# A change to a kernel

A Trainium2 kernel in Tile. Each change is traced through the code before it is run; then its result is given, and at the end why.

## The inputs

From the reference program:

~~~python
D_MODEL = 1024
BATCH = 1
SEQ = 1024
DEPTH = 2
DEC_BATCH = 8
DEC_SEQ = 1
PAST_LEN = 8192
PAGE_SIZE = 128
N_MIXERS = 2
EXPAND = 2
D_INNER = EXPAND * D_MODEL
A_EXPAND_RATIO = 128
A_HEADS = D_MODEL // A_EXPAND_RATIO
A_DK = A_EXPAND_RATIO
A_DV = D_INNER // A_HEADS
A_CHUNK = 64
B_CHUNK = 128
B_GROUPS = 8
B_DG = D_INNER // B_GROUPS
PLE_DIM = 256
N_A = (DEPTH + 1) // 2
N_B = DEPTH // 2
EPS = 1e-6
kernel_name = "hgrn2_chunkmlp_hybrid_step"
_drawn_inputs = setup_inputs
def setup_inputs(seed: int = 0) -> dict:
    key = jax.random.key(seed)
    ks = jax.random.split(key, 24)
    nrm = jax.random.normal
    f32 = jnp.float32
    return {
        "x_prompt": nrm(ks[0], (BATCH, SEQ, D_MODEL), f32),
        "x_sample": nrm(ks[1], (DEC_BATCH, DEC_SEQ, D_MODEL), f32),
        "state_hgrn": nrm(ks[2], (N_A, DEC_BATCH, A_HEADS, A_DK, A_DV), f32),
        "p_prompt": nrm(ks[3], (DEPTH, BATCH, SEQ, PLE_DIM), f32),
        "p_sample": nrm(ks[4], (DEPTH, DEC_BATCH, DEC_SEQ, PLE_DIM), f32),
        "norm_mix": 1.0 + 0.05 * nrm(ks[5], (DEPTH, D_MODEL), f32),
        "w_in_a": nrm(ks[6], (N_A, D_MODEL, 3 * D_INNER), f32) * D_MODEL ** -0.5,
        "lb_logits": nrm(ks[7], (N_A, A_HEADS * A_DK), f32),
        "gnorm_a": 1.0 + 0.05 * nrm(ks[8], (N_A, A_DV), f32),
        "w_out_a": nrm(ks[9], (N_A, D_INNER, D_MODEL), f32) * D_INNER ** -0.5,
        "w_in_b": nrm(ks[10], (N_B, D_MODEL, 3 * D_INNER), f32) * D_MODEL ** -0.5,
        "ln_v_g": 1.0 + 0.05 * nrm(ks[11], (N_B, D_INNER), f32),
        "ln_v_b": 0.02 * nrm(ks[12], (N_B, D_INNER), f32),
        "w_spatial": nrm(ks[13], (N_B, B_GROUPS, B_CHUNK, B_CHUNK), f32) * B_CHUNK ** -0.5,
        "b_spatial": 1.0 + 0.1 * nrm(ks[14], (N_B, B_GROUPS, B_CHUNK), f32),
        "w_out_b": nrm(ks[15], (N_B, D_INNER, D_MODEL), f32) * D_INNER ** -0.5,
        "norm_ple": 1.0 + 0.05 * nrm(ks[16], (DEPTH, D_MODEL), f32),
        "w_ple_gate": nrm(ks[17], (DEPTH, D_MODEL, D_MODEL), f32) * D_MODEL ** -0.5,
        "w_ple_proj": nrm(ks[18], (DEPTH, PLE_DIM, D_MODEL), f32) * PLE_DIM ** -0.5,
        "norm_final": 1.0 + 0.05 * nrm(ks[19], (D_MODEL,), f32),
    }
def setup_inputs(seed=0):
    import zlib
    import numpy as np
    out = dict(_drawn_inputs(seed))
    spreads = {}
    factors = {'ln_v_b': 2.907, 'norm_ple': 5.219}
    for name, (base, spread) in spreads.items():
        noise = np.random.default_rng([zlib.crc32(name.encode()), seed]).standard_normal(out[name].shape)
        drawn = base * np.exp(spread * noise) if base else spread * noise
        out[name] = __import__('jax').numpy.asarray(drawn.astype(out[name].dtype))
    for name, factor in factors.items():
        out[name] = (out[name] * factor).astype(out[name].dtype)
    return out
~~~

## The kernel

This version passes the check below. Parts that the changes do not touch are left out, as marked.

~~~python
import itertools
from contextlib import ExitStack
import concourse.bass as bass
import concourse.tile as tile
from concourse import mybir
from concourse._compat import with_exitstack
F32 = mybir.dt.float32
F32R = mybir.dt.float32r
I32 = mybir.dt.int32
U8 = mybir.dt.uint8
AF = mybir.ActivationFunctionType
ALU = mybir.AluOpType
PSUM = bass.MemoryType.PSUM
DRAM = bass.MemoryType.DRAM
P = 128
D = 1024
KT = D // P
SEQ = 1024
NS = 8
T = SEQ + NS
DI = 2048
MI = DI // P
NH = 8
DV = 256
PD = 256
EPS = 1e-6
CLAMP = 2.0 ** -26
# ... lines 28 to 33 stand in the diff
DL = 4
KB = 1
SDEL = ((6, 3), (6, 2), (4, 2))
NDEL = (((1, 2), (1, 3), (2, 2)), ((2, 2), (2, 4), (3, 3)))
OFF = (0, 384, 768)
W = (384, 384, 264)
NT = (3, 3, 2)
CH = (0, 1, 2)
class Ticks:
    def __init__(self):
        self.now = 0
        self.procs = []
    def spawn(self, gen, delay=0):
        self.procs.append([self.now + delay, None, gen])
    def tick(self):
        self.now += 1
        for p in list(self.procs):
            self._run(p)
    def _run(self, p):
        while p in self.procs and self.now >= p[0] and (p[1] is None or p[1]()):
# ... lines 54 to 65 left out
def trunk_kernel(ctx, tc, xT, st, pT, nrm, wina, lbl, gna, wouta, winb, lng, lnb, lngr, lnbr,
# ... lines 67 to 69 left out
    V, A, G, PE = nc.vector, nc.scalar, nc.gpsimd, nc.tensor
    ctx.enter_context(tc.manual_schedule(engines={mybir.EngineType.PE}))
    tk = Ticks()
    def pool(stack, name, bufs=1, **kw):
        return stack.enter_context(tc.tile_pool(name=name, bufs=bufs, reuse_waits="tile", **kw))
    cp = pool(ctx, "const")
    dram = ctx.enter_context(tc.tile_pool(name="dram", bufs=1, space=DRAM))
    wp = pool(ctx, "wts", 2)
    pp = pool(ctx, "psum", space=PSUM)
# ... lines 79 to 83 left out
    g32 = cp.tile([P, 5, KT], F32, name="g32")
    ozd = [dram.tile([P, MI, W[c]], F32, name=f"ozd{c}") for c in CH]
    ppd = [[dram.tile([P, T], F32, name=f"ppd{l}_{m}") for m in range(KT)] for l in range(2)]
    with ExitStack() as s:
        zp = pool(s, "warm")
        zps = pool(s, "warm_ps", space=PSUM)
        zf = zp.tile([P, 512], F32, name="zf")
        V.memset(zf, 0.0)
        zr = zp.tile([P, 512], F32R, name="zr")
        V.tensor_copy(zr, zf)
# ... lines 94 to 115 stand in the diff
    ws, nst = [None], [0]
    def split_weights(src, width, names, pl):
        hi = pl.tile([P, width], F32R, name=names[0], **names[2])
        lo = pl.tile([P, width], F32R, name=names[1], **names[2])
        A.copy(hi, src)
        V.tensor_tensor(lo, src, hi.bitcast(F32), ALU.subtract)
        return hi, lo
    PLAIN = ("whi", "wlo", {})
    SUMS = ("shi", "slo", dict(bufs=4))
    staged = {}
    def fetch_weights(n):
        src = wsrc[order[n][0]]
        for i in order[n][1:]:
            src = src[i]
        staged[n] = wp.tile([P, 1024], F32, name="wstg")
        nc.sync.dma_start(staged[n], src)
# ... lines 132 to 153 stand in the diff
        G.tensor_tensor(t, a21, a22, ALU.add)
        s1 = split_weights(t, 512, SUMS, ws[0])
        G.tensor_tensor(t, t, a11, ALU.subtract)
        s2 = split_weights(t, 512, SUMS, ws[0])
        t3 = ws[0].tile([P, 512], F32, name="ssum", bufs=2)
        G.tensor_tensor(t3, a11, a21, ALU.subtract)
        s3 = split_weights(t3, 512, SUMS, ws[0])
        G.tensor_tensor(t, a12, t, ALU.subtract)
        s4 = split_weights(t, 512, SUMS, ws[0])
        w1 = split_weights(a[1], 1024, PLAIN, wp)
        return w0, w1, (s1, s2, s3, s4)
    taken = [0]
    def take(*key):
        n = taken[0]
        assert order[n] == key, (order[n], key)
        load(n)
        load(n + 1, key[0] == "b")
        taken[0] += 1
        return loaded[n]
    last, rest = {}, {}
    def split(hi, lo, src, eng=V):
        last["split"] = A.copy(hi, src)
        last["lo"] = eng.tensor_tensor(lo, src, hi.bitcast(F32), ALU.subtract)
    def mm3(ps, wh, wl, xh, xl, first, last, more=False):
        PE.matmul(ps, wh, xh, start=first, stop=False, skip_group_check=more)
        PE.matmul(ps, wh, xl, start=False, stop=False, skip_group_check=more)
        PE.matmul(ps, wl, xh, start=False, stop=last, skip_group_check=more)
    def blk(t, j):
        return t[:, j * P:(j + 1) * P]
# ... lines 183 to 186 left out
    def drain(fill=None, per=0):
# ... lines 188 to 195 left out
    def accum_sq(sp, ssq, src, first, last, w, eng=G):
        if first:
            A.activation(ssq, src, AF.Square)
            return
        sq = sp.tile([P, 384], F32, name="sql", bufs=1) if last else sp.tile([P, 384], F32, name="tmp", bufs=4)
        if last:
            with tc.high_priority(offset=PRI):
                A.activation(sq[:, :w], src, AF.Square)
                if w == W[2]:
                    rest["sq"] = sq
                else:
                    V.tensor_tensor(ssq, ssq, sq[:, :w], ALU.add)
        else:
            A.activation(sq[:, :w], src, AF.Square)
            eng.tensor_tensor(ssq, ssq, sq[:, :w], ALU.add)
    def norm_sum(sp, ssq, c):
        cols = NT[c] + (c == 2)
        pss = pp.tile([P, 512], F32, name="pss", tag="po", bufs=1)
        parts = ssq if isinstance(ssq, list) else [ssq]
        if c == 2 and "sq" in rest:
            parts = parts + [rest.pop("sq")]
# ... lines 217 to 232 left out
        with tc.high_priority(offset=PRI):
# ... lines 234 to 238 left out
            t = sp.tile([P, 384], F32, name="tmp", bufs=4)
# ... lines 240 to 243 left out
    def proj(wt, xh, xl, c):
        wh, wl = wt
        ps = pp.tile([P, 512], F32, name="ps_proj", tag="mm", bufs=3)
        for k in range(KT):
            mm3(ps[:, :W[c]], blk(wh, k), blk(wl, k), xh[:, k, :], xl[:, k, :], k == 0, k == KT - 1)
            if k == 3:
                tk.tick()
        return ps
    def load_p(ap, l, c, ph, pl, behind=None, to=None):
        stg = ap.tile([P, 2, W[c]], F32, name=f"pstg{c}", bufs=1)
        nc.sync.dma_start(stg, pT[l][:, :, OFF[c]:OFF[c] + W[c]])
        ph[c], pl[c] = to or [ap.tile([P, 2, W[c]], F32R, name=f"p{x}{c}") for x in "hl"]
# ... lines 256 to 258 left out
    def places(stg):
        n = [0]
        def place(c, mm):
            pl_, tag, bufs = stg[n[0] % len(stg)]
            n[0] += 1
            return pl_.tile([P, 384], F32, name="pple_t", tag=tag, bufs=bufs)[:, :W[c]]
        return place
    def pple(l, ph, pl, half, place):
        wh, wl = take("p", l, half)
        for c in CH:
            for mm in range(4):
                ps = pp.tile([P, 512], F32, name="ps_pple", tag="mm", bufs=3)
                for k in range(2):
                    b = 2 * mm + k
                    mm3(ps[:, :W[c]], blk(wh, b), blk(wl, b), ph[c][:, k, :], pl[c][:, k, :], k == 0, k == 1)
                t = place(c, mm)
                with tc.high_priority(offset=PRI if l else 0):
                    last["pple"] = A.copy(t, ps[:, :W[c]])
                nc.sync.dma_start(ppd[l][4 * half + mm][:, OFF[c]:OFF[c] + W[c]], t)
                yield 1
    def load_split(hi, lo, src, stg):
# ... lines 280 to 302 stand in the diff
    def stage2(tp, bufs):
        return lambda w: tp.tile([P, 2, 384], F32, name="zstg", bufs=bufs)[:, :, :w]
    def one(tile):
        return lambda w: tile()[:, :w].rearrange("p (k t) -> p k t", k=1)
    def run(gen):
        for _ in gen:
            pass
    def out_half(ps, wt, zt, c, hf):
        for k in range(8):
# ... lines 312 to 318 stand in the diff
        return {(c, 0): (hh[c], hl[c], 8) for c in CH}
    def p_in_act(l, stage, load=True):
        fh, fl = (t.rearrange("p k t -> p (k t)")[:, :2 * T].rearrange("p (k t) -> p k t", k=2)
                  for t in (hh[2], hl[2]))
        for c in CH:
            o = slice(OFF[c], OFF[c] + W[c])
            for k in range(2 if load else 0):
                load_split(fh[:, k, o], fl[:, k, o], pT[l][:, k, o], stage(W[c]))
        return ([fh[:, :, OFF[c]:OFF[c] + W[c]] for c in CH], [fl[:, :, OFF[c]:OFF[c] + W[c]] for c in CH])
    ap = pool(ctx, "act")
    def new_act():
        return ([ap.tile([P, KT, W[c]], F32R, name=f"bh{c}") for c in CH],
                [ap.tile([P, KT, W[c]], F32R, name=f"bl{c}") for c in CH])
    sA = ExitStack()
    hh, hl = new_act()
    fq = pool(sA, "fkq")
    s0 = ExitStack()
    sp = pool(s0, "n0")
# ... lines 337 to 342 left out
    ph, pl = [None] * 3, [None] * 3
# ... lines 344 to 357 left out
    fill = pple(0, ph, pl, 0, places([(sp, "pple_t", 9)] * 9 + [(fq, "q", 3)] * 3))
    def first_norm(c):
# ... lines 360 to 362 left out
        eng = V if c == 0 else G
# ... lines 364 to 376 left out
        ps = proj(wt, hh[c], hl[c], c)
# ... lines 378 to 388 left out
        ps = proj(wt, hh[c], hl[c], c)
# ... lines 390 to 396 left out
        return dict(f=[], k=[], q=[], vh=[], vl=[], zs=[], dec={}, oz={})
# ... lines 398 to 400 left out
    for i, _ in enumerate(fill):
# ... lines 402 to 429 left out
    def head_proj(h, r):
        if h:
            wt = take("a", 8 + h)
            for c in CH:
                fk(h, r, wt, c)
            wt = take("a", h)
# ... lines 436 to 441 left out
        for c in CH:
            r["vh"].append(wa.tile([P, NT[c], DV], F32R, name=f"vh{c}"))
            r["vl"].append(wa.tile([P, NT[c], DV], F32R, name=f"vl{c}"))
# ... lines 445 to 447 left out
        for m in range(2):
            wt = take("a", 16 + 2 * h + m)
# ... lines 450 to 456 left out
        for c in CH:
            r["zs"].append(wa.tile([P, 2, W[c]], F32, name=f"zs{c}"))
# ... lines 459 to 486 left out
        lag = 2 + c
        gen = load_zt(zt, [(c, 0)], (stage2(wa, 2), one(lambda: fq.tile([P, 384], F32, name="f", bufs=3)))[c],
                      2 - c, lag, False)
        for _ in range(lag):
            next(gen)
        yield lambda: r.get(f"z{c}")
        for _ in gen:
            yield 1
    def v_token_major(h, r, m, c, vf):
        pt = pp.tile([P, 3, P], F32, name="pt_v", tag="pt", bufs=1)
# ... lines 497 to 507 left out
    def decay(h, r, c):
# ... lines 509 to 584 left out
        pt = pp.tile([P, 3, P], F32, name="pt_k", tag="mm", bufs=3)
# ... lines 586 to 596 left out
        with tc.high_priority(offset=PRI if last_head[0] else 0):
# ... lines 598 to 602 left out
        with tc.high_priority(offset=PRI):
            V.tensor_scalar(e, ss, DV * EPS, None, ALU.add)
        return rsqrt(wa, e, n)
    def out_transpose(on, tag="pt", bufs=1):
        pt = pp.tile([P, 2, P], F32, name="pt_o", tag=tag, bufs=bufs)
# ... lines 608 to 610 left out
    def recur(h, r):
        S = Sh = Sl = None
        for c in CH:
# ... lines 614 to 617 left out
            for i in range(NT[c]):
# ... lines 619 to 621 left out
                po = pp.tile([P, DV], F32, name="po", tag="po", bufs=1)
# ... lines 623 to 642 left out
    def finish(h, r, c, ss, ons):
# ... lines 644 to 649 left out
        oz = r["oz"][c] = wa.tile([P, 2, 384], F32, name="oz", bufs=2)
        for i in range(n):
            pt = out_transpose(ons[i])
# ... lines 653 to 660 left out
    def sample(h, r):
# ... lines 662 to 696 left out
        A.activation(on, on, AF.Copy, scale=y)
        yield OD[1]
        yield lambda: r.get("z2") and 2 in r["oz"]
        pt = out_transpose(on, "mm", 3)
        oz = r["oz"][2]
# ... lines 702 to 707 left out
    zt = {}
# ... lines 709 to 712 left out
    ph, pl = r["p"]
    pre = {}
    def last_fill():
        yield from pple(0, ph, pl, 1, places([(wa, t, 2 if t == "vf" else 1) for t in ("vf", "E", "R", "vf", "X", "Y")]))
        run(load_zt(zt, [(2, 0)], stage2(wa, 2), tie=False))
        assert not any(p[2].__name__ == "reload" for p in tk.procs)
        pre["w"] = take("oa", 0, 0)
        for c in (0, 1):
            pre[c] = pp.tile([P, 512], F32, name="ps_o", tag="mm", bufs=3)
            yield from out_half(pre[c], pre["w"], zt, c, 0)
    fill = last_fill()
    drain(fill, 1)
# ... lines 725 to 730 stand in the diff
        s = ExitStack()
        hp = pool(s, "h", side="right")
        rows = [[hp.tile([P, W[c]], F32, name=f"h{c}_{m}") for m in range(KT)] for c in CH]
        return s, rows, pool(s, "small", side="right")
# ... lines 735 to 803 stand in the diff
            pg = proj(wg, hh[c], hl[c], c)
            gt = sp.tile([P, 384], F32, name="tmp", bufs=4)
            with tc.high_priority(offset=PRI if m >= KT - 2 else 0):
                A.activation(gt[:, :w], pg[:, :w], AF.Sigmoid)
                V.tensor_tensor(gt[:, :w], gt[:, :w], pj[:, OFF[c]:OFF[c] + w], ALU.mult)
                V.tensor_tensor(hr[c][m], hr[c][m], gt[:, :w], ALU.add)
            accum_sq(sp, ssq[c], hr[c][m], m == 0, m == KT - 1, w)
            if l == 0:
                nc.sync.dma_start(hd[m][:, OFF[c]:OFF[c] + w], hr[c][m])
            tk.tick()
# ... lines 814 to 817 left out
        def pair(m):
            a, b = start(m), start(m + 1)
            for c in CH:
                group(m, c, *a)
                group(m + 1, c, *b)
                if m == KT - 2:
                    done(c)
        pair(0)
        for m in range(2, KT - 2):
            if m == 3 and mid:
                mid()
            a = start(m)
            for c in CH:
                group(m, c, *a)
        pair(KT - 2)
# ... lines 833 to 841 stand in the diff
            rs = norm_sum(sp, ssq[c], c)
        yield d[1]
        pbc = norm_bc(rs, c)
        w = W[c]
        with tc.high_priority(offset=PRI):
            for j in range(KT):
                t = hr[c][j]
# ... lines 849 to 857 stand in the diff
            with tc.issue_after(last["norm"].ins):
                V.tensor_tensor(b11, b12, b11, ALU.subtract)
                V.tensor_tensor(b12, b22, b12, ALU.subtract)
                V.tensor_tensor(b22, b22, b11, ALU.subtract)
                V.tensor_tensor(b21, b21, b22, ALU.subtract)
                for i, t in ((1, b22), (0, b11), (2, b12)):
                    split(xm[i][0][:, j, :], xm[i][1][:, j, :], t)
            yield 1
    with ExitStack() as sG:
        ep = pool(sG, "pj")
        ssq2 = new_ssq()
        hn = new_act()
        with ExitStack() as s:
            pq = pool(s, "p1", side="right")
            ph, pl = [None] * 3, [None] * 3
# ... lines 873 to 880 left out
    hh, hl = hn
    ws[0] = pool(sB, "wsum")
# ... lines 883 to 891 left out
    def vgroup(m, c, src, d=2):
        w = W[c]
        gv = wide()
        A.activation(gv[:, :w], src, AF.Gelu_apprx_tanh)
        if c == 2:
            G.tensor_copy(gvs[:, m, :], gv[:, 256:264])
        tk.spawn(vstore(m, c, gv), d)
    def vstore(m, c, gv):
        pt = pp.tile([P, 3, P], F32, name="pt_g", tag="pt", bufs=1)
# ... lines 901 to 927 left out
    wb2 = pool(sB, "workB2", side="right")
    wst = wb2.tile([P, 8, P], F32, name="wst")
    nc.sync.dma_start(wst, wsp)
    G.affine_select(wst, wst, [[0, 8], [1, P]], ALU.is_ge, 0.0, base=0, channel_multiplier=-1)
    bspb = wb2.tile([P, 8, P], F32, name="bspb")
    nc.sync.dma_start(bspb, bsp.partition_broadcast(P))
    w0 = wb2.tile([P, 8, 1], F32, name="w0")
    nc.sync.dma_start(w0, wsp[0, :, 0:1].partition_broadcast(P))
    rw = wb2.tile([P, 8, P], F32, name="rw")
    def row_sums():
        for g in range(8):
            pr = pp.tile([P, 512], F32, name="pr", tag="po", bufs=1)
            PE.matmul(pr[:, :P], ones, wst[:, g, :], start=True, stop=True)
# ... lines 941 to 1017 stand in the diff
    def layer_norm():
        for n in range(8):
            V.bn_aggr(mv[:, n, :], stats[:, n].rearrange("p m s -> p (m s)"))
        ve = wb.tile([P, 8], F32, name="ve")
        V.tensor_scalar(ve, mv[:, :, 1], EPS, None, ALU.add)
        ln["rstd"] = rsqrt(wb, ve, 8)
        sv = wb2.tile([P, MI, NS], F32, name="sv")
        sx = wb2.tile([P, MI, NS], F32, name="sx")
        s1 = wb.tile([P, NS], F32, name="s1")
        se = wb.tile([P, 8], F32, name="se")
        def reduce(src):
            V.tensor_reduce(s1, src.rearrange("p m b -> p b m"), mybir.AxisListType.X, ALU.add)
# ... lines 1030 to 1041 left out
        yield 3
        pr = total()
        sr_e = wb.tile([P, 8], F32, name="sr_e")
        V.tensor_scalar(sr_e, pr[:, :NS], 1.0 / DI, EPS, ALU.mult, ALU.add)
        srs = rsqrt(wb, sr_e, 8)
        bc = lambda col: col.rearrange("p (m o) -> p m o", o=1).broadcast_to([P, MI, NS])
        V.tensor_tensor(sx, sx, srs.rearrange("p (o b) -> p o b", o=1).broadcast_to([P, MI, NS]), ALU.mult)
        V.tensor_tensor(sx, sx, bc(lg[:, 0, :]), ALU.mult)
        V.tensor_tensor(sv, sx, bc(lg[:, 1, :]), ALU.add)
        nc.sync.dma_start(cv_s, sv)
        for g in range(8):
            V.tensor_scalar(ss_[:, 2 * g:2 * g + 2, :], sv[:, 2 * g:2 * g + 2, :], w0[:, g, 0:1],
# ... lines 1054 to 1060 stand in the diff
            V.scalar_tensor_tensor(bt, rw[:, g, :], lg[:, 1, 2 * g + mm:2 * g + mm + 1], bspb[:, g, :],
                                   ALU.mult, ALU.add)
            bts.append(bt)
        ss = {}
        def pre(mm, c):
            m = 2 * g + mm
            w, nt, n0 = W[c], NT[c], OFF[c] // P
            pss = p2[0].tile([P, 3, P], F32, name="psp", tag="p2", bufs=2)
            for i in range(nt):
                PE.matmul(pss[:, i, :], vn[:, n0 + i, mm * P:(mm + 1) * P], wst[:, g, :], start=True, stop=True)
            s = ss[mm, c] = wb2.tile([P, 384], F32, name="s", bufs=3)
            with tc.high_priority(offset=PRI):
                V.scalar_tensor_tensor(s[:, :nt * P].rearrange("p (n t) -> p n t", t=P), pss[:, :nt, :],
                                       lg[:, 0, m:m + 1],
                                       bts[mm].rearrange("p (o t) -> p o t", o=1).broadcast_to([P, nt, P]),
                                       ALU.mult, ALU.add)
            if c == 2:
                G.tensor_copy(s[:, 256:264], ln["s"][:, m, :])
            G.tensor_tensor(s[:, :w], s[:, :w], us[mm, c][:, :w], ALU.mult)
        def out(mm, c, src):
            w, s = W[c], ss[mm, c]
            sg = wb2.tile([P, 384], F32, name="sg", bufs=2)
            with tc.high_priority(offset=PRI if g == 7 else 0):
                A.activation(sg[:, :w], src, AF.Sigmoid)
# ... lines 1085 to 1091 stand in the diff
            A.activation(us[mm, c][:, :W[c]], src, AF.Gelu_apprx_tanh)
# ... lines 1093 to 1099 stand in the diff
            V.tensor_scalar(vn[:, n, :], vn[:, n, :], mv[:, n, 0:1], ln["rstd"][:, n:n + 1], ALU.subtract, ALU.mult)
        gb = wb2.tile([P, 2, DV], F32, name="gb", bufs=1)
        nc.sync.dma_start(gb[:, 0, :], lngr[g].partition_broadcast(P))
        nc.sync.dma_start(gb[:, 1, :], lnbr[g].partition_broadcast(P))
        cv = gb[:, 0, :]
        G.tensor_tensor(cv, vn[:, 7, :], cv, ALU.mult)
        G.tensor_tensor(cv, cv, gb[:, 1, :], ALU.add)
        nc.sync.dma_start(cv_p[:, g * DV:(g + 1) * DV], cv)
# ... lines 1108 to 1115 stand in the diff
                                    [t[:, 3 * i:3 * i + 3, :].rearrange("p a b -> p (a b)") for t in (rw, bspb)
                                     for i in range(2)] + [gb.rearrange("p a b -> p (a b)")[:, :384]])
            zq = load_zt(zt, [(1, 0), (0, 0), (1, 4)],
                         lambda w: next(zq_to)[:, :w].rearrange("p (k t) -> p k t", k=1),
                         1, ZQ, False)
            def fetch(n):
                return lambda: [next(zq, None) for _ in range(n)]
# ... lines 1123 to 1135 stand in the diff
        def final(c):
            yield FDEL[c][0]
            with tc.high_priority(offset=PRI):
                rs = norm_sum(sp, ssq4[c], c)
            yield FDEL[c][1]
            pbc = norm_bc(rs, c)
            w = W[c]
            for j in range(0, KT, 2):
                t = ep.tile([P, 2, 384], F32, name="yt", bufs=6)
                for i in range(2):
                    V.scalar_tensor_tensor(t[:, i, :w], hr[c][j + i], g32[:, 4, j + i:j + i + 1], pbc[:, :w],
# ... lines 1147 to 1151 left out
def kernel(**inputs):
# ... lines 1153 to 1167 left out
    pt = [fm(np.concatenate([i["p_prompt"][l].reshape(SEQ, PD), i["p_sample"][l].reshape(NS, PD)]))
# ... lines 1169 to 1180 left out
    arrays = dict(
        xT=fm(x),
        st=cc(i["state_hgrn"][0].transpose(1, 2, 0, 3)),
# ... lines 1184 to 1189 left out
        winb=wtiles(i["w_in_b"][0]),
# ... lines 1191 to 1206 left out
    for n, a in arrays.items():
        feed["in_" + n] = a
        args.append(nc.dram_tensor("in_" + n, a.shape, _mybir.dt.from_np(a.dtype), kind="ExternalInput").ap())
    for n, s in outs.items():
        args.append(nc.dram_tensor("out_" + n, s, _mybir.dt.float32, kind="ExternalOutput").ap())
# ... lines 1212 to 1221 left out
~~~

## The check

Each version is built for the chip and then run in the instruction-level simulator with its race detector on. The run must end, and the outputs must be finite and agree with the reference within bounds. A version can fail by a data race, a semaphore race, a deadlock, NaN or inf, wrong values, a read of memory that it has not written, or a refusal by the build. The simulator fills memory that was never written with NaN and refuses most reads of bytes that still belong to an earlier tile. Tile gives a tile its slot at its first write; tiles of one tag take their slots in the order in which the code first writes them, while other ready work may be reordered; a deadlock over slots is found when the kernel is built. The race detector takes semaphore waits and drains, with what follows from them, as order. Queue order serves between TensorE's matmuls and transposes, except in the row-tile case below; on another engine it does not order a compute instruction's write after an earlier compute instruction's read, whatever the distance. It also counts as data races, when nothing orders them, two engines on one PSUM bank and 32-partition quadrant, reads included; two matmuls from different row tiles of one tiling mode into one bank and quadrant; and two Pool instructions in which different Q7 cores both read or both write the same 16 partitions, the cores being counted from each operand's start partition. A wait on an engine's compute instruction covers its earlier compute instructions. Most reads of SBUF or PSUM bytes last written under another tensor's name are refused, padding included.

## Change 1, to the kernel above

~~~diff
--- before.py
+++ after.py
@@ -28,6 +28,7 @@
 PRI = 400
 NWARM = 12
 ZQ = 7
+ZR = 3
 FDEL = ((2, 2), (2, 2), (1, 3))
 SQD = (0, 6, 12)
 OD = (4, 4)
@@ -94,22 +95,22 @@
         zo = zps.tile([P, 512], F32, name="zo")
         for _ in range(NWARM):
             PE.matmul(zo, zr[:, :P], zr, start=True, stop=True)
+    def out_order(l):
+        return ([("o" + l, m, 0) for m in range(2)] + [("O" + l, m, 0) for m in range(2, KT, 2)] +
+                [("O" + l, m, 1) for m in range(0, KT - 2, 2)] + [("o" + l, m, 1) for m in range(KT - 2, KT)])
     order = [("p", 0, 0)]
     for h in range(NH):
         order += [("a", 8 + h), ("a", h), ("a", 16 + 2 * h), ("a", 17 + 2 * h),
                   ("a", 32 + 2 * h), ("a", 33 + 2 * h)]
     order += [("p", 0, 1)]
-    half_order = [(m, f) for q in range(0, KT, 2) for m, f in
-                  (((q, 0), (q + 1, 0), (q, 1), (q + 1, 1)) if q == 0 else
-                   ((q, 0), (q, 1), (q + 1, 0), (q + 1, 1)))]
-    order += [("oa", m, f) for m, f in half_order]
+    order += out_order("a")
     order += [("g", 0, m) for m in range(KT)]
     order += [("p", 1, 0)]
     order += [("b", MI + m) for m in range(4)] + [("B", MI + m) for m in range(4, MI, 2)]
     for g in range(8):
         order += [("B", 2 * g), ("B", 2 * MI + 2 * g)]
     order += [("p", 1, 1)]
-    order += [("ob", m, f) for m, f in half_order]
+    order += out_order("b")
     order += [("g", 1, m) for m in range(KT)]
     wsrc = {"p": wproj, "a": wina, "oa": wouta, "g": wgate, "b": winb, "ob": woutb}
     loaded = {}
@@ -132,22 +133,22 @@
     def load(n, wait=False):
         if n >= len(order) or n in loaded or wait and order[n][0] == "B":
             return
-        if order[n][0] == "B":
-            loaded[n] = load_unit(order[n][1])
+        if order[n][0][0].isupper():
+            loaded[n] = load_unit(*order[n])
             return
         if n not in staged:
             fetch_weights(n)
         stg = staged.pop(n)
         with tc.high_priority(offset=PRI if order[n][:2] == ("p", 1) or order[n][0] == "b" else 0):
             loaded[n] = split_weights(stg, 1024, PLAIN, wp)
-    def load_unit(m):
+    def load_unit(key, m, f=None):
         a = []
         for _ in range(2):
             a.append(ws[0].tile([P, 1024], F32, name="wstg3", bufs=1) if nst[0] % 3 == 2 else
                      wp.tile([P, 1024], F32, name="wstg"))
             nst[0] += 1
         for i in range(2):
-            nc.sync.dma_start(a[i], winb[m + i])
+            nc.sync.dma_start(a[i], winb[m + i] if f is None else wsrc[key.lower()][m + i, f])
         a11, a12, a21, a22 = (a[i][:, j * 512:(j + 1) * 512] for i in range(2) for j in range(2))
         w0 = split_weights(a[0], 1024, PLAIN, wp)
         t = ws[0].tile([P, 512], F32, name="ssum", bufs=2)
@@ -280,23 +281,24 @@
         nc.sync.dma_start(stg, src)
         split(hi, lo, stg)
     def load_zt(zt, parts, stage, n=2, lag=0, tie=True):
-        todo = [(c, k0, k) for c, k0 in parts for k in range(0, zt[c, k0][2], n)]
+        todo = [(ozd[c][:, k0 + k:k0 + k + n, :], *(x[:, k:k + n, :] for x in zt[c, k0][:2]), W[c])
+                for c, k0 in parts for k in range(0, zt[c, k0][2], n)]
+        return load_list(todo, stage, lag, tie)
+    def load_list(todo, stage, lag=0, tie=True, engines=(V,)):
         stg = []
         def fetch(i):
             if i < len(todo):
-                c, k0, k = todo[i]
-                stg.append(stage(W[c]))
-                last["zt"] = nc.sync.dma_start(stg[i], ozd[c][:, k0 + k:k0 + k + n, :])
+                stg.append(stage(todo[i][3]))
+                last["zt"] = nc.sync.dma_start(stg[i], todo[i][0])
         for i in range(len(todo) + lag):
             if not lag:
                 fetch(i)
             if i >= lag:
-                c, k0, k = todo[i - lag]
-                zh, zl, _ = zt[c, k0]
-                hi = A.copy(zh[:, k:k + n, :], stg[i - lag])
+                _, zh, zl, _ = todo[i - lag]
+                hi = A.copy(zh, stg[i - lag])
                 if tie:
                     tc.keep_in_program_order(hi)
-                V.tensor_tensor(zl[:, k:k + n, :], stg[i - lag], zh[:, k:k + n, :].bitcast(F32), ALU.subtract)
+                engines[i % len(engines)].tensor_tensor(zl, stg[i - lag], zh.bitcast(F32), ALU.subtract)
             if lag:
                 fetch(i)
             yield
@@ -312,7 +314,7 @@
             k0 = max(q for cc, q in zt if cc == c and q <= 8 * hf + k)
             zh, zl = (x[:, 8 * hf + k - k0, :] for x in zt[c, k0][:2])
             mm3(ps[:, :W[c]], blk(wt[0], k), blk(wt[1], k), zh, zl,
-                hf == 0 and k == 0, hf == 1 and k == 7)
+                k == 0, k == 7)
             if k % 4 == 3:
                 yield 2
     def new_zt():
@@ -725,6 +727,8 @@
     for _ in fill:
         pass
     sA.close()
+    tx = pool(ctx, "mix")
+    xm = [(tx.tile([P, 4, 384], F32R, name=f"xmh{i}"), tx.tile([P, 4, 384], F32R, name=f"xml{i}")) for i in range(3)]
     hd = [dram.tile([P, T], F32, name=f"hd{m}") for m in range(KT)]
     p2[0] = pool(ctx, "p2b", space=PSUM)
     def open_rows():
@@ -735,69 +739,192 @@
     sH, hr, sp = open_rows()
     def new_ssq():
         return [sp.tile([P, W[c]], F32, name=f"ssq{c}", bufs=1) for c in CH]
-    def out_phase(key, zt, ssq, first, done, pre, parts, late, fill=None):
+    def unit(wt, b, up, out, pre=None, early=False, then={}):
+        w0, w1, (s1, s2, s3, s4) = wt
+        half = lambda w, j: tuple(x[:, j * 512:(j + 1) * 512] for x in w)
+        a11, a12, a22 = half(w0, 0), half(w0, 1), half(w1, 1)
+        b11, b21, b22, t1, t2, t3, t4, (xh, xl) = (b[x] for x in ("b11", "b21", "b22", "t1", "t2", "t3", "t4", "c2"))
+        pre = pre or (lambda m, c: None)
+        def bank():
+            return pp.tile([P, 512], F32, name="ps_proj", tag="mm", bufs=3)
+        def prod(ps, w, x, more=False):
+            for k in range(4):
+                mm3(ps[:, :384], blk(w[0], k), blk(w[1], k), x[0][:, k, :], x[1][:, k, :], k == 0 and not more,
+                    k == 3, more)
+            tk.tick()
+        def last(m):
+            pre(m, 2)
+            out(m, 2, proj((w0, w1)[m], xh, xl, 2)[:, :W[2]])
+            tk.tick()
+        def after(i):
+            if i in then:
+                then[i]()
+        if early:
+            last(0)
+            last(1)
+            after(0)
+        ps1 = bank()
+        prod(ps1, a11, b11)
+        after(1)
+        u2 = up.tile([P, 384], F32, name="u2", bufs=2)
+        A.copy(u2, ps1[:, :384])
+        ps = bank()
+        prod(ps, s2, t2)
+        with tc.high_priority(offset=PRI):
+            V.tensor_tensor(u2, ps[:, :384], u2, ALU.add)
+        after(2)
+        pre(0, 0)
+        prod(ps1, a12, b21, True)
+        out(0, 0, ps1[:, :384])
+        after(3)
+        if not early:
+            last(0)
+        ps = bank()
+        prod(ps, s1, t1)
+        u4 = up.tile([P, 384], F32, name="u4", bufs=2)
+        with tc.high_priority(offset=PRI):
+            V.tensor_tensor(u4, ps[:, :384], u2, ALU.add)
+        after(4)
+        pre(1, 1)
+        psd_ = pp.tile([P, 384], F32, name="ps_d", tag="pA", bufs=1)
+        prod(psd_, s3, t3)
+        c22 = up.tile([P, 384], F32, name="c22", bufs=2)
+        with tc.high_priority(offset=PRI):
+            V.tensor_tensor(c22, psd_, u4, ALU.add)
+        out(1, 1, c22)
+        after(5)
+        pre(0, 1)
+        ps = bank()
+        prod(ps, s4, b22)
+        with tc.high_priority(offset=PRI):
+            V.tensor_tensor(u4, ps[:, :384], u4, ALU.add)
+        out(0, 1, u4)
+        after(6)
+        pre(1, 0)
+        prod(psd_, a22, t4, True)
+        with tc.high_priority(offset=PRI):
+            V.tensor_tensor(u2, psd_, u2, ALU.add)
+        out(1, 0, u2)
+        after(7)
+        if not early:
+            last(1)
+    def halves(c, *names):
+        return {n: tuple(x[:, 4 * j:4 * j + 4, :] for x in (hh[c], hl[c])) for j, n in enumerate(names)}
+    def mix_rows(b11, b12, b21, b22):
+        V.tensor_tensor(b11, b12, b11, ALU.subtract)
+        V.tensor_tensor(b12, b22, b12, ALU.subtract)
+        V.tensor_tensor(b22, b22, b11, ALU.subtract)
+        V.tensor_tensor(b21, b21, b22, ALU.subtract)
+    tdr = {}
+    def out_phase(key, b, ssq, first, done, pre, begin):
         with ExitStack() as s:
-            st = stage2(pool(s, "zstg"), 3)
-            zp = pool(s, "oz")
+            ws[0] = pool(s, "wsumo")
+            up = pool(s, "uo")
+            def raw():
+                return sp.tile([P, 384], F32, name="raw", tag="tmp", bufs=4)
+            def zr(w):
+                return up.tile([P, 384], F32, name="zr", bufs=ZR)[:, :w]
             def load_h(m):
-                if m < KT:
-                    src = xT[:, m] if first else hd[m]
-                    with tc.issue_after(last["zt"].ins):
-                        for c in CH:
-                            nc.sync.dma_start(hr[c][m], src[:, OFF[c]:OFF[c] + W[c]])
-            for c, k0, nk in parts:
-                zt[c, k0] = (zp.tile([P, nk, W[c]], F32R, name=f"zh{c}_{k0}"),
-                             zp.tile([P, nk, W[c]], F32R, name=f"zl{c}_{k0}"), nk)
-            if fill:
-                to = itertools.cycle([hr[c][m] for c in (2, 0) for m in range(4)])
-                more = load_zt(zt, late[0], one(lambda: next(to)), 1, 8)
-                todo = load_zt(zt, late[1], st, 2, 3)
-                for gen, n in ((more, 8), (todo, 3)):
-                    for _ in range(n):
-                        next(gen)
-                for _ in fill:
-                    tk.tick()
-                for _ in range(8):
-                    next(more)
-                run(todo)
-                run(more)
-            else:
-                run(load_zt(zt, late, st, tie=False))
-            for m in range(4):
-                load_h(m)
+                src = xT[:, m] if first else hd[m]
+                for c in CH:
+                    nc.sync.dma_start(hr[c][m], src[:, OFF[c]:OFF[c] + W[c]])
+            def quarters(k, rows):
+                for (c, o), t in zip(((0, 0), (1, 0), (0, 4), (1, 4)), rows):
+                    nc.sync.dma_start(t, ozd[c][:, k + o, :])
+            rows = [[raw() for _ in range(4)]] + [[hr[c][2 * j + i] for i in range(2) for c in (0, 1)] for j in (1, 2, 3)]
+            begin(up, rows, quarters, load_h)
+            def mix_first():
+                for j in range(4):
+                    mix_rows(*rows[j])
+                    for n, t in (("t2", rows[j][3]), ("t1", rows[j][0]), ("t3", rows[j][1])):
+                        split(b[n][0][:, j, :], b[n][1][:, j, :], t)
+                    yield 1
             def bank():
                 return pp.tile([P, 512], F32, name="ps_o", tag="mm", bufs=3)
-            def half(ps, wt, c, hf):
-                for _ in out_half(ps, wt, zt, c, hf):
+            def part(ps, wt, c, first, last):
+                for k in range(8):
+                    xh, xl = ([x[:, k] for x in b["c2"]] if c == 2 else
+                              [x[:, k % 4] for x in b[("b21" if k > 3 else "b11") if c == 0 else "b22" if k > 3 else "b12"]])
+                    mm3(ps[:, :W[c]], blk(wt[0], k), blk(wt[1], k), xh, xl, k == 0, k == 7)
+                    if k == 3:
+                        yield 1
+            def plain(ps, wt, c):
+                for _ in part(ps, wt, c, True, True):
                     tk.tick()
-            def add(m, c, ps):
-                with tc.high_priority(offset=PRI if m == KT - 1 else 0):
-                    V.tensor_tensor(hr[c][m], hr[c][m], ps[:, :W[c]], ALU.add)
-                accum_sq(sp, ssq[c], hr[c][m], m == 0, m == KT - 1, W[c])
-                if m == KT - 1:
-                    done(c)
+                tk.tick()
+                return ps
+            def add(m, c, src, end):
+                eng = V if src.space == PSUM else G
+                with tc.high_priority(offset=PRI if end and m >= KT - 2 else 0):
+                    eng.tensor_tensor(hr[c][m], hr[c][m], src[:, :W[c]], ALU.add)
+                if end:
+                    accum_sq(sp, ssq[c], hr[c][m], m == 0, m == KT - 1, W[c])
+                    if m == KT - 1:
+                        done(c)
+            tk.spawn(mix_first(), 1)
             wt = pre["w"] if pre else take(key, 0, 0)
             for c in CH:
                 if c not in pre:
-                    pre[c] = bank()
-                    half(pre[c], wt, c, 0)
+                    pre[c] = plain(bank(), wt, c)
+                add(0, c, pre[c], False)
             wt = take(key, 1, 0)
-            pre1 = [pp.tile([P, 384], F32, name="ps_o1", tag=t, bufs=1) for t in ("pA", "po", "pt")]
             for c in CH:
-                half(pre1[c], wt, c, 0)
-            for m, pm in ((0, pre), (1, pre1)):
-                wt = take(key, m, 1)
-                for c in CH:
-                    half(pm[c], wt, c, 1)
-                    add(m, c, pm[c])
-            for m in range(2, KT):
-                wts = [take(key, m, hf) for hf in range(2)]
-                load_h(m + 2)
-                for c in CH:
-                    ps = bank()
-                    for hf in range(2):
-                        half(ps, wts[hf], c, hf)
-                    add(m, c, ps)
+                add(1, c, plain(pp.tile([P, 384], F32, name="ps_o1", tag=("pA", "po", "pt")[c], bufs=1), wt, c), False)
+                if c == 1:
+                    while any(p[2].__name__ == "mix_first" for p in tk.procs):
+                        tk.tick()
+                    b["t4"] = b.pop("b12")
+                    for j in range(4):
+                        split(b["t4"][0][:, j, :], b["t4"][1][:, j, :], rows[j][2])
+                    for m in range(2, KT):
+                        load_h(m)
+            if not tdr:
+                for n in ("t1", "t2", "t3", "t4"):
+                    tdr[n] = dram.tile([P, 4, 384], F32, name="d" + n)
+            def mix_second():
+                for j in range(4):
+                    t = [raw() for _ in range(4)]
+                    quarters(8 + j, t)
+                    yield 3
+                    mix_rows(*t)
+                    for n, x in zip(("t1", "t3", "t4", "t2"), t):
+                        nc.sync.dma_start(tdr[n][:, j, :], x)
+                    yield 1
+            tk.spawn(mix_second(), 2)
+            def quarter(n, to=None):
+                src = {"b11": ozd[0][:, 8:12], "b21": ozd[0][:, 12:16], "b12": ozd[1][:, 8:12],
+                       "b22": ozd[1][:, 12:16]}.get(n)
+                src = tdr[n] if src is None else src
+                return [(src[:, k, :], b[to or n][0][:, k, :], b[to or n][1][:, k, :], 384) for k in range(4)]
+            def jobs():
+                todo = quarter("b11") + quarter("t2") + quarter("b21")
+                todo += [(ozd[2][:, 8 + k, :], b["c2"][0][:, k, :], b["c2"][1][:, k, :], W[2]) for k in range(8)]
+                todo += quarter("t1") + quarter("t3") + quarter("b22") + quarter("t4")
+                return load_list(todo, zr, ZR, False, (V, G))
+            def steps(gen, n):
+                return lambda: [next(gen, None) for _ in range(n)]
+            for f in range(2):
+                for m in range(2, KT, 2) if f == 0 else range(0, KT - 2, 2):
+                    wt = take(key.capitalize(), m, f)
+                    then = {}
+                    if (f, m) == (0, KT - 2):
+                        assert not any(p[2].__name__ == "mix_second" for p in tk.procs)
+                        gen = jobs()
+                        steps(gen, ZR)()
+                        then = {2: 4, 3: 4, 4: 4, 5: 8, 6: 4, 7: 4}
+                    elif (f, m) == (1, 0):
+                        then = {1: 4, 2: 4}
+                    elif (f, m) == (1, KT - 4):
+                        gen = load_list(quarter("b12", "t1"), zr, 4, False, (V, G))
+                        steps(gen, 4)()
+                        then = {4: 4}
+                    unit(wt, b, up, lambda i, c, src: add(m + i, c, src, f == 1), early=(f, m) == (0, KT - 2),
+                         then={i: steps(gen, n) for i, n in then.items()})
+            b["b12"] = b["t1"]
+            wts = [take(key, m, 1) for m in (KT - 2, KT - 1)]
+            for c in CH:
+                for m, wt in zip((KT - 2, KT - 1), wts):
+                    add(m, c, plain(bank(), wt, c), True)
     def ple(l, ep, hh, hl, ssq, done, mid=None):
         def group(m, c, wg, pj):
             w = W[c]
@@ -833,9 +960,22 @@
     def norm_spawn(c, ssq, gi, act, d):
         tk.spawn(norm_proc(sp, ssq[c], lambda j: hr[c][j], gi, act[0][c], act[1][c], c, d[c]))
     ssq = new_ssq()
-    act = new_act()
-    out_phase("oa", zt, ssq, True, lambda c: norm_spawn(c, ssq, 1, act, NDEL[0]), pre,
-              [(c, 8, 8) for c in CH], [(c, 8) for c in CH])
+    acts = []
+    def norm_next(ssq, gi, d):
+        def done(c):
+            if not c:
+                acts.append(new_act())
+            norm_spawn(c, ssq, gi, acts[-1], d)
+        return done
+    def begin(up, rows, quarters, load_h):
+        for j in range(4):
+            quarters(j, rows[j])
+            if j < 2:
+                load_h(j)
+    out_phase("oa", dict(halves(0, "b11", "b21"), **halves(1, "b12", "b22"), c2=(hh[2], hl[2]),
+                         **{f"t{i + 1}": x for i, x in enumerate(xm)}),
+              ssq, True, norm_next(ssq, 1, NDEL[0]), pre, begin)
+    act = acts[-1]
     def norm_rows(c, ssq, gi, out, d):
         yield d[0]
         with tc.high_priority(offset=PRI):
@@ -849,9 +989,7 @@
                 V.scalar_tensor_tensor(t, t, g32[:, gi, j:j + 1], pbc[:, :w], ALU.mult, ALU.mult)
                 split(out[0][c][:, j, :], out[1][c][:, j, :], t, V if j % 2 else G)
         last["norm"] = last["lo"]
-    tx = pool(ctx, "mix")
     sB = ExitStack()
-    xm = [(tx.tile([P, 4, 384], F32R, name=f"xmh{i}"), tx.tile([P, 4, 384], F32R, name=f"xml{i}")) for i in range(3)]
     def mix():
         for j in range(4):
             b11, b12, b21, b22 = hr[0][j], hr[1][j], hr[0][j + 4], hr[1][j + 4]
@@ -941,77 +1079,10 @@
             V.tensor_copy(rw[:, g, :], pr[:, :P])
             yield 3
     tk.spawn(row_sums(), 20)
-    def unit(wt, out, pre=None, early=False, then=()):
-        w0, w1, (s1, s2, s3, s4) = wt
-        half = lambda w, j: tuple(x[:, j * 512:(j + 1) * 512] for x in w)
-        a11, a12, a22 = half(w0, 0), half(w0, 1), half(w1, 1)
-        side = lambda c, j: (hh[c][:, 4 * j:4 * j + 4, :], hl[c][:, 4 * j:4 * j + 4, :])
-        b11, b21, t4, b22 = side(0, 0), side(0, 1), side(1, 0), side(1, 1)
-        t1, t2, t3 = xm
-        pre = pre or (lambda m, c: None)
-        def bank():
-            return pp.tile([P, 512], F32, name="ps_proj", tag="mm", bufs=3)
-        def prod(ps, w, x, more=False):
-            for k in range(4):
-                mm3(ps[:, :384], blk(w[0], k), blk(w[1], k), x[0][:, k, :], x[1][:, k, :], k == 0 and not more,
-                    k == 3, more)
-            tk.tick()
-        def last(m):
-            pre(m, 2)
-            out(m, 2, proj((w0, w1)[m], hh[2], hl[2], 2)[:, :W[2]])
-            tk.tick()
-        def after(i):
-            if i < len(then) and then[i]:
-                then[i]()
-        if early:
-            last(0)
-            last(1)
-            after(0)
-        ps1 = bank()
-        prod(ps1, a11, b11)
-        u2 = wb2.tile([P, 384], F32, name="u2", bufs=2)
-        A.copy(u2, ps1[:, :384])
-        ps = bank()
-        prod(ps, s2, t2)
-        with tc.high_priority(offset=PRI):
-            V.tensor_tensor(u2, ps[:, :384], u2, ALU.add)
-        after(2)
-        pre(0, 0)
-        prod(ps1, a12, b21, True)
-        out(0, 0, ps1[:, :384])
-        after(3)
-        if not early:
-            last(0)
-        ps = bank()
-        prod(ps, s1, t1)
-        u4 = wb2.tile([P, 384], F32, name="u4", bufs=2)
-        with tc.high_priority(offset=PRI):
-            V.tensor_tensor(u4, ps[:, :384], u2, ALU.add)
-        after(4)
-        pre(1, 1)
-        psd_ = pp.tile([P, 384], F32, name="ps_d", tag="pA", bufs=1)
-        prod(psd_, s3, t3)
-        c22 = wb2.tile([P, 384], F32, name="c22", bufs=2)
-        with tc.high_priority(offset=PRI):
-            V.tensor_tensor(c22, psd_, u4, ALU.add)
-        out(1, 1, c22)
-        after(5)
-        pre(0, 1)
-        ps = bank()
-        prod(ps, s4, b22)
-        with tc.high_priority(offset=PRI):
-            V.tensor_tensor(u4, ps[:, :384], u4, ALU.add)
-        out(0, 1, u4)
-        pre(1, 0)
-        prod(psd_, a22, t4, True)
-        with tc.high_priority(offset=PRI):
-            V.tensor_tensor(u2, psd_, u2, ALU.add)
-        out(1, 0, u2)
-        after(7)
-        if not early:
-            last(1)
+    wide_b = dict(halves(0, "b11", "b21"), **halves(1, "t4", "b22"), c2=(hh[2], hl[2]),
+                  **{f"t{i + 1}": x for i, x in enumerate(xm)})
     for m in range(4, MI, 2):
-        unit(take("B", MI + m), lambda i, c, src: vgroup(m + i, c, src), early=m == 4)
+        unit(take("B", MI + m), wide_b, wb2, lambda i, c, src: vgroup(m + i, c, src), early=m == 4)
     mv = wb.tile([P, 8, 2], F32, name="mv")
     ss_ = wb2.tile([P, MI, NS], F32, name="ss_")
     ln = {}
@@ -1054,7 +1125,7 @@
                             bspb[:, g, 0:1], ALU.mult, ALU.add)
         ln["s"] = ss_
     tk.spawn(layer_norm(), 4)
-    def spatial(g, vn, us, wt, then=()):
+    def spatial(g, vn, us, wt, then={}):
         bts = []
         for mm in range(2):
             bt = wb2.tile([P, P], F32, name="bt", bufs=2)
@@ -1085,7 +1156,7 @@
                 V.tensor_tensor(sg[:, :w], sg[:, :w], src, ALU.mult)
                 V.tensor_tensor(s[:, :w], s[:, :w], sg[:, :w], ALU.mult)
             nc.sync.dma_start(ozd[c][:, 2 * g + mm, :], s[:, :w])
-        unit(wt, out, pre, bool(then), then)
+        unit(wt, wide_b, wb2, out, pre, bool(then), then)
     def gated(us):
         def out(mm, c, src):
             us[mm, c] = wide()
@@ -1093,7 +1164,7 @@
         return out
     for g in range(8):
         us = {}
-        unit(take("B", 2 * g), gated(us))
+        unit(take("B", 2 * g), wide_b, wb2, gated(us))
         vn = wb2.tile([P, 8, DV], F32, name="vn", bufs=1)
         nc.sync.dma_start(vn, vraw[g])
         for n in range(8):
@@ -1108,8 +1179,7 @@
         if g < 7:
             spatial(g, vn, us, take("B", 2 * MI + 2 * g))
         else:
-            zt = {(0, 0): (hh[0], hl[0], 8), (1, 0): (*xm[1], 4), (1, 4): (*xm[0], 4), (1, 8): (*xm[2], 4),
-                  (0, 8): (hh[1], hl[1], 8), (2, 8): (hh[2], hl[2], 8)}
+            zt = {(0, 0): (hh[0], hl[0], 8), (1, 0): (*xm[1], 4), (1, 4): (*xm[0], 4), (2, 0): (hh[2], hl[2], 8)}
             ph, pl = p_in_act(1, None, False)
             free = ws[0].tile([P, 1024], F32, name="wstg3", bufs=1)
             zq_to = itertools.cycle([free[:, 384 * i:384 * i + 384] for i in range(2)] +
@@ -1123,13 +1193,29 @@
             def first():
                 fetch(ZQ)()
                 p_in_act(1, lambda w: ws[0].tile([P, 512], F32, name="ssum", bufs=2)[:, :w])
-            spatial(g, vn, us, take("B", 2 * MI + 2 * g), (first, None, fetch(4), fetch(8), fetch(4)))
+            spatial(g, vn, us, take("B", 2 * MI + 2 * g), {0: first, 2: fetch(4), 3: fetch(8), 4: fetch(4)})
     sB.close()
     sH, hr, sp = open_rows()
     ssq3 = new_ssq()
-    act3 = new_act()
-    out_phase("ob", zt, ssq3, False, lambda c: norm_spawn(c, ssq3, 3, act3, NDEL[0]), {},
-              [(1, 12, 4), (2, 0, 8)], [[(2, 0), (2, 8)], [(0, 8), (1, 8), (1, 12)]], pple(1, ph, pl, 1, lambda c, mm: hr[c][4 + mm]))
+    def begin(up, rows, quarters, load_h):
+        tags = [("u2", 2), ("u4", 2), ("c22", 2)]
+        place = itertools.cycle([t for t, n in tags for _ in range(n)])
+        def to(c, mm):
+            t = next(place)
+            return up.tile([P, 384], F32, name="pple_t", tag=t, bufs=dict(tags)[t])[:, :W[c]]
+        more = load_zt(zt, [(2, 0)], lambda w: up.tile([P, 384], F32, name="zr", bufs=ZR)[:, :w].rearrange("p (k t) -> p k t", k=1), 1, ZR)
+        for _ in range(ZR):
+            next(more)
+        for j in range(4):
+            quarters(j, rows[j])
+            if j < 2:
+                load_h(j)
+        for _ in pple(1, ph, pl, 1, to):
+            tk.tick()
+        run(more)
+    out_phase("ob", dict(halves(0, "b11", "b21"), **halves(1, "t1", "t2"), c2=(hh[2], hl[2]), b12=xm[1], b22=xm[0], t3=xm[2]),
+              ssq3, False, norm_next(ssq3, 3, NDEL[0]), {}, begin)
+    act3 = acts[-1]
     with ExitStack() as sE:
         ep = pool(sE, "end")
         ssq4 = new_ssq()
~~~

### Trace

1. The diff, hunk by hunk.
- `ZR = 3` is the depth of the new staging tag `zr`.
- `out_order` gives per layer: plain (0,0), (1,0); units m = 2, 4, 6 with f = 0; units m = 0, 2, 4 with f = 1; plain m = 6, 7 with f = 1.
- `load`/`load_unit` now take upper-case keys "B", "Oa", "Ob".
- `load_zt` is split into a list builder and `load_list`, with selectable subtract engines.
- `out_half` starts and stops each half by itself.
- Pool "mix" and `xm` move up, before the rows are opened.
- `unit` moves up and takes `b`, `up` and a dict `then`.
- `out_phase` is rewritten: tags `tmp`, `zr`, `u2`, `u4`, `c22`, `pA`, `po`, `pt`, `mm`; DRAM `tdr`; rows `hr`; sums `ssq`.
- `norm_next` makes the new activation tiles late.
- The g = 7 code and the second `begin` change which tiles hold layer b's operands.

2. Weight order. `take("oa", 0, 0)` in `last_fill` prefetches ("oa",1,0), lower case, so no `ws[0]` is needed. `take(key, 1, 0)` prefetches ("Oa",2,0), which goes to `load_unit`, and by then `ws[0] = pool(s, "wsumo")` has run. `"oa".capitalize()` is "Oa" and `wsrc[key.lower()][m + i, f]` picks the same tile as `fetch_weights` does by two indexings. The loops take (2,0), (4,0), (6,0), (0,1), (2,1), (4,1), then (6,1) and (7,1), matching `out_order`. The assertion in `take` holds.

3. Group flags. `out_half` now has `k == 0, k == 7`. The first half of m = 0 ends complete in its bank and `add(0, c, pre[c], False)` adds it to the row. The second half is added later by a unit. No group remains half open, so this closes.

4. Is the algebra of `mix_rows` right? The arguments are (b11, b12, b21, b22), and `quarters` fills them as (c0,k), (c1,k), (c0,k+4), (c1,k+4). The result is b11 := b12-b11 = t1, b12 := b22-b12 = t3, b22 := b22-t1 = t2, b21 := b21-t2 = t4. `mix_first` splits `rows[j][3]` to t2, `[0]` to t1, `[1]` to t3, and later `[2]` to t4. `mix_second` writes ("t1","t3","t4","t2") in the same argument order. With s1 = a21+a22, s2 = s1-a11, s3 = a11-a21 and s4 = a12-s2, the unit's c22 = P7+P5+P6+P1 and its other three sums agree too.

5. Row staging. For j = 1, 2, 3 the rows use `hr[0..1][2j]` and `hr[0..1][2j+1]`, that is m = 2 to 7. `load_h(0)` and `load_h(1)` touch only m = 0, 1. `load_h` of 2 to 7 follows the t4 splits, the last readers. `rows[0]` holds all four `tmp` slots, and `mix_second` is spawned after those readers are written. There is no slot cycle visible here.

6. Does the refill overwrite an operand still wanted? `jobs` has 12 + 8 + 16 = 36 items; with lag 3 that is 39 steps. The calls give 3 + 4+4+4+8+4+4 + 4+4 = 39. In unit (f=0, m=6), b11 is replaced at `after(2)`, after `prod(ps1, a11, b11)`; t2 at 3, after its product; b21 at 4, after `prod(ps1, a12, b21, True)`; c2 at 5, and `early` has already used it. t1 goes at 6 and t3 at 7. b22 and t4 follow at 1 and 2 of the next unit, before their products there. The counts fit.

7. The later list `quarter("b12", "t1")` runs with lag 4 against three `zr` slots. Its fourth DMA wants the slot of the first. The first's copy waits for the old t1 matmuls, which do not wait for that DMA. The copies come at `after(4)`, after `prod(ps, s1, t1)`. The printed lines show no cycle.

8. Now the sums of squares. `ssq = new_ssq()` only declares three tiles; no printed line between there and the units writes them. The adds for f = 0 pass `end` False, so `accum_sq` is not called. The first call is in unit (f=1, m=0), through `lambda i, c, src: add(m + i, c, src, f == 1)`. The question is whether m = 0 reaches each chunk before m = 1.
The `out` calls in `unit`, with `early` False, run: `out(0, 0, ps1...)`, `last(0)` giving (0,2), `out(1, 1, c22)`, `out(0, 1, u4)`, `out(1, 0, u2)`, `last(1)` giving (1,2).
Chunk 0: m = 0, then m = 1. Chunk 2: m = 0, then m = 1. Chunk 1: m = 1 first, then m = 0.

9. Follow chunk 1. `add(1, 1, c22, True)` calls `accum_sq(sp, ssq[1], hr[1][1], False, False, 384)`. It takes the else branch: `A.activation(sq[:, :w], src, AF.Square)`, then on Pool `eng.tensor_tensor(ssq, ssq, sq[:, :w], ALU.add)`. That instruction reads `ssq[1]`, and it is also the tile's first write. Nobody has written those bytes under that name. Next, `add(0, 1, u4, True)` has first = True and runs `A.activation(ssq, src, AF.Square)`, overwriting the tile. The NaN or stale value therefore vanishes, but the square of row 1 is lost from 384 tokens' norms as well. In the old loop m = 0 was finished for all chunks before m = 1, so the `first` flag was sound there.

10. Does an omitted line rescue it? `accum_sq` and `new_ssq` are printed whole, and so is `unit`. The read happens on every schedule, since the add depends only on `sq` and on a tile with no earlier writer.

11. Remaining places. In `add`, `eng = V if src.space == PSUM else G` keeps Pool off PSUM, as the PSUM page of the Trainium skill requires; whether `.space` exists on these views is not shown. `norm_next` makes the activation tiles at done(0); each chunk's slot is first written by its norm, after that chunk's last plain product. The total SBUF space cannot be formed from the printed lines.

12. Weighing. The read of `ssq[1]` before any write is certain and met in layer a's unit (0, f=1). These bytes lie in a pool opened after the head phase closed its pools, so they most likely still belong to an earlier tile, and the simulator should refuse the read. Were they never written, they would hold NaN. The lost term, giving wrong norms, would only come later. The forecast is a refused read of unwritten memory.

Verdict before the run: it reads memory that it has not written, or goes out of bounds (chance of passing: 4 in 100).

### Result

The version read memory that it had not written, or went out of bounds.

~~~text
RuntimeError: Attempt to read data for sbuf tensor ssq1_10192 (id: 1512) accessed memory that's potentially conflicting with
  - zs0_9297 (line 460, id: 1352)
~~~

## Trying a fix

Steps 8 and 9 found this fault: `ssq1_10192` (id 1512) is their `ssq[1]`, and `zs0_9297` (line 460, id 1352) owns its unwritten bytes. A per-chunk record of begun sums repairs both layers while leaving the unit's product order alone.

~~~diff
--- before.py
+++ after.py
@@ -859,7 +859,9 @@
                     eng.tensor_tensor(hr[c][m], hr[c][m], src[:, :W[c]], ALU.add)
                 if end:
-                    accum_sq(sp, ssq[c], hr[c][m], m == 0, m == KT - 1, W[c])
+                    accum_sq(sp, ssq[c], hr[c][m], c not in begun, m == KT - 1, W[c])
+                    begun.add(c)
                     if m == KT - 1:
                         done(c)
+            begun = set()
             tk.spawn(mix_first(), 1)
             wt = pre["w"] if pre else take(key, 0, 0)
~~~

Chunk 1 now starts its sum with row 1 and adds row 0; chunks 0 and 2 still start with row 0, so all eight rows enter once. No tile or space is added. The old run already got past the build. A race or a wrong operand in the later refills, or anywhere in layer b, may still have been hidden, but the recounted refill order favours a pass. Chance of passing: 80 in 100.

The patched version passed the check.

The run confirms that the sums no longer read unwritten bytes and that the check found no later fault in either layer; the patched version was not run on a chip. The patch cures the fault: the initialising call is now chosen by arrival. It gives up no part of the change. `accum_sq` in `ple` keeps `m == 0`, which is sound there, since `pair(0)` adds row 0 before row 1 in each chunk.

## Why change 1 failed

The rule that bytes left under another tensor's name may not be read is the check's, and the message applies it. The old loop protected these lines: it added m = 0 for all chunks before m = 1, so the flag `m == 0` fell on the first call of each chunk.

A chip would be harmed too (not run): `A.activation(ssq, src, AF.Square)` for row 0 would overwrite the sum, so row 1's square would be missing from the norms of chunk 1's 384 tokens.

The trace in hindsight. Steps 8 and 9 decided it, and they hold: the output order of `unit`, listed per chunk, was followed to the unwritten read. Step 12 expected an earlier tile's bytes rather than NaN, and the message confirms it. The second fault named, the lost square of row 1, comes from the same flag, and the patched version does not have it. The doubts of step 11, `.space` on the views and the total of SBUF space, rested on facts not printed; the passing run settles both, as it does the absence of a slot cycle in steps 5 and 7.

To carry over. When an accumulator is initialised by a flag tied to a row index and the producer is replaced by one that emits blocks in another order, list the emission order for each accumulator and check that the flagged call comes first in every one.
